# A change to a kernel

A Trainium2 kernel in Tile. Each change is traced through the code before it is run; then its result is given, and at the end why.

## The inputs

From the reference program:

~~~python
D_MODEL = 1024
BATCH = 1
SEQ = 256
DEPTH = 1
D_MIX = D_MODEL
C_CONV = D_MIX // 4
C_POOL = D_MIX // 4
C_ATTN = D_MIX - C_CONV - C_POOL
DIFF_HEADS = 4
DIFF_HEAD_DIM = C_ATTN // (2 * DIFF_HEADS)
CONV_WIDTH = 31
POOL_WINDOWS = (2, 4, 8, 16)
POOL_GROUP = C_POOL // len(POOL_WINDOWS)
N_IN = 2 * C_CONV + C_POOL + 3 * C_ATTN
N_EXPERT_GROUPS = 4
EXPERTS_PER_GROUP = 4
N_EXPERTS = N_EXPERT_GROUPS * EXPERTS_PER_GROUP
D_EXPERT = D_MODEL // 4
MOE_TOP_K = 2
ATTN_BLOCK = 128
NORM_EPS = 1e-6
CTX_LEN = 256
GRID_W = 64
CHUNK = 64
EPS = 1e-6
HG_DK = 128
HG_HEADS = D_MODEL // HG_DK
HG_DV = D_MODEL // HG_HEADS
HG_FDIM = HG_HEADS * HG_DK
HG_VDIM = HG_HEADS * HG_DV
ML_HEADS = 4
ML_DV = D_MODEL // ML_HEADS
ML_DK = ML_DV // 2
ML_QKDIM = ML_HEADS * ML_DK
ML_VDIM = ML_HEADS * ML_DV
CONV_W = 5
N_GROUPS = 4
EXPERTS_PER_GROUP_2 = 8
N_EXPERTS_2 = N_GROUPS * EXPERTS_PER_GROUP_2
TOP_K = 2
D_EXPERT_2 = 512
SEG_OFFSETS = tuple(int(o) for o in np.cumsum(SEG_SIZES))
def setup_inputs(seed=0):
    out = dict(first_inputs(seed))
    for name, value in second_inputs(seed + 1).items():
        if name != "x":
            out[name + "_2"] = value
    return out
def setup_inputs(seed=0):
    import zlib
    import numpy as np
    out = dict(_drawn_inputs(seed))
    spreads = {}
    factors = {'conv_b': 4.044,
     'conv_ln_g': 4.606,
     'conv_ln_b': 6.299,
     'conv_pw_b': 3.904,
     'pool_scale': 3.928,
     'q_norm_g': 4.39,
     'k_norm_g': 4.476,
     'router_g_b': 23.919,
     'router_e_b': 8.0,
     'ctx_2': 3.545,
     'b_ada_2': 3.578,
     'norm1_g_2': 8.0,
     'norm2_g_2': 5.136,
     'hg_lb_logits_2': 8.0,
     'hg_norm_g_2': 8.0,
     'ml_conv_b_2': 200.0,
     'ml_norm_g_2': 64.0,
     'b_group_2': 8.0,
     'b_router_2': 27.067,
     'final_norm_g_2': 22.105,
     'ml_conv_w_2': 3.903}
    for name, (base, spread) in spreads.items():
        noise = np.random.default_rng([zlib.crc32(name.encode()), seed]).standard_normal(out[name].shape)
        drawn = base * np.exp(spread * noise) if base else spread * noise
        out[name] = jnp.asarray(drawn.astype(out[name].dtype))
    for name, factor in factors.items():
        out[name] = (out[name] * factor).astype(out[name].dtype)
    return out
~~~

## The kernel

This version passes the check below. Parts that the changes do not touch are left out, as marked.

~~~python
import itertools
import math
from contextlib import ExitStack, nullcontext
import numpy as np
import concourse.bass as bass
import concourse.tile as tile
from concourse import mybir
F32 = mybir.dt.float32
F32R = mybir.dt.float32r
I32 = mybir.dt.int32
U8 = mybir.dt.uint8
AF = mybir.ActivationFunctionType
ALU = mybir.AluOpType
AX = mybir.AxisListType
PSUM = bass.MemoryType.PSUM
SP = mybir.EngineType.SP
T = 256
D = 1024
KD = 8
EPS = 1e-6
NEG = -1.0e30
BIG = 3.0e38
CAP = 64
NG = 19
NW = 10
NST = 4
ADA1 = 6
ADAR = 3
# ... lines 29 to 33 left out
PRE2 = 10
PRE1 = 8
MID = 5
NSPILL = 8
YA = 3
NPOOL = 10
TACT = 1
FILL = 2
AH = 4
ORD = 1
H1 = 1
LE = 3
LK = 3
SQ = 0
SA = 4
C_ID = 0
C_J = 128
C_IOTA = 256
C_SEL2 = C_IOTA + 64
C_E8 = C_SEL2 + 2
C_GD = C_E8 + 64
C_ED = C_GD + 4
C_EI = C_ED + 32
C_JI = C_EI + 32
C_N = C_JI + 8
C1_DM = C_N
C1_IC = C1_DM + 384
C_MB = C1_IC + 512
C_LT = C_MB + 1024
C_ONE = C_LT + 128
C1_N = C_ONE + 128
LEVELS = (1, 2, 4, 8, 16)
# ... lines 66 to 108 left out
def body(tc, I, cst_d, msk_d, out_d, tap=None, stop=None):
    with ExitStack() as es:
        _body(es, tc, I, cst_d, msk_d, out_d, tap or (lambda *a: None), stop)
def _body(es, tc, I, cst_d, msk_d, out_d, tap, stop):
    nc = tc.nc
    V, A, G, PE, SY = nc.vector, nc.scalar, nc.gpsimd, nc.tensor, nc.sync
    cp = es.enter_context(tc.tile_pool(name="cp", bufs=1))
    gp = es.enter_context(tc.tile_pool(name="gp", bufs=NG))
    sp = es.enter_context(tc.tile_pool(name="sp", bufs=2))
    pm = es.enter_context(tc.tile_pool(name="pm", bufs=4, space=PSUM))
    px = es.enter_context(tc.tile_pool(name="px", bufs=4, space=PSUM))
    def U(name, shape, dt=F32):
        return gp.tile([128] + shape, dt, tag="g8", name=name)
    def R2(name, dt=F32):
        t = U(name, [2, D], dt)
        return [t[:, i, :] for i in range(2)]
    def mm_ps(name, shape=(512,)):
        return pm.tile([128] + list(shape), F32, tag="mm", name=name)
    def ax_ps(name, shape=(512,)):
        return px.tile([128] + list(shape), F32, tag="aux", name=name)
    def S(name, shape, dt=F32, bufs=None):
        kw = {} if bufs is None else {"bufs": bufs}
        return sp.tile([128] + list(shape), dt, tag=name, name=name, **kw)
    def W(name, shape, dt=F32):
        return sp.tile([128] + list(shape), dt, tag="t2k", name=name, bufs=NW)
    t2 = {}
    def mm(out, lhsT, rhs, start, stop):
        t2["mm"] = PE.matmul(out, lhsT, rhs, start=start, stop=stop, skip_group_check=True)
        return t2["mm"]
    xr = R2("xr")
    for i in range(2):
        SY.dma_start(xr[i], I["x"][0, 128 * i:128 * i + 128, :])
    cst = cp.tile([128, C_N], F32, name="cst")
    A.dma_start(cst[:, 0:C_J], cst_d[:, 0:C_J])
    ident = cst[:, C_ID:C_ID + 128]
    jmat = cst[:, C_J:C_J + 128]
    lto = cp.tile([128, 256], F32R, name="lto")
    lt, ones1 = lto[:, 0:128], lto[:, 128:256]
    ones = ones1.bitcast(F32)
    def after(i):
        return tc.issue_after(i.ins if hasattr(i, "ins") and not hasattr(i, "engine") else i)
    def stage(st, items, eng):
        off, where = 0, []
        for ap in items:
            n = ap.shape[0]
            eng.dma_start(st[off:off + n, 0:ap.shape[1]], ap)
            where.append(off)
            off += n
        return where, off
    def rows(ap):
        return ap.rearrange("(k c) -> k c", c=128)
# ... lines 160 to 173 left out
    def by_four(name, ap):
        n = ap.shape[0] // 512
        t = cp.tile([128, 4 * n], F32, name=name)
        A.dma_start(t.rearrange("p (h k) -> p h k", k=4), ap.rearrange("(h p k) -> p h k", p=128, k=4))
        return t
    colG = cp.tile([128, 8], F32, name="colG")
    colA = cp.tile([128, 128], F32, name="colA")
    colB = cp.tile([128, 128], F32, name="colB")
    colC = cp.tile([128, 128], F32, name="colC")
    def to_cols(st, n, col):
        p = ax_ps("pcol")
        PE.transpose(p[:, :n], st[:n, :], ident[:n, :n])
        V.tensor_copy(col[:, :n], p[:, :n])
    to_cols(stG, nG, colG)
    (oFG, oCB, oLG, oLB, oPB, oPS, oSN, oCW, oQN, oKN) = wA
    def hk(t, k, a, b):
        return t[k // 4][:, k % 4, a:b] if isinstance(t, list) else t[:, k, a:b]
    def wload(ap, shape, name="w"):
        t = U(name, shape)
        SY.dma_start(t.rearrange("p (h k) n -> p h k n", h=2) if len(ap.shape) == 4 else t, ap)
        return t
    def piece(w, r0, nk, c0, n):
        hi = U("hi", [nk, n], F32R)
        lo = U("lo", [nk, n], F32R)
        for a in range(2):
            ks = slice(nk // 2 * a, nk // 2 * (a + 1))
            t = sp.tile([128, nk // 2, n], F32, tag="st4", name="w", bufs=NST)
            SY.dma_start(t, w[r0 + 64 * nk * a:r0 + 64 * nk * (a + 1), c0:c0 + n].rearrange("(k p) n -> p k n", p=128))
            t2["hi"] = A.activation(hi[:, ks], t, AF.Copy)
            t2["lo"] = V.tensor_tensor(lo[:, ks], t, hi[:, ks].bitcast(F32), op=ALU.subtract)
        return hi, lo
    class Jobs:
        def __init__(self, look):
            self.q, self.n, self.i, self.look, self.kept = [], 0, 0, look, {}
        def add(self, loads, run, first=None):
            self.q.append([loads, run, None, first])
        def ahead(self, n):
            while self.n < min(n, len(self.q)):
                j = self.q[self.n]
                j[2] = [f() for f in j[0]]
                self.n += 1
        def run(self, count):
            for _ in range(count):
                j = self.q[self.i]
                self.i += 1
                if j[3]:
                    j[3]()
                self.ahead(self.i + self.look)
                yield from j[1](*j[2])
        def ch(self, w, c0, h, n, evac):
            def run(pc):
                hi, lo = pc
                hT = h()
                for c in range(2):
                    p = mm_ps("pg")
                    for k in range(KD):
                        wh, wl = hi[:, k, 128 * c:128 * c + 128], lo[:, k, 128 * c:128 * c + 128]
                        mm(p[:, :n], wh, hk(hT[0], k, 0, n), k == 0, False)
                        mm(p[:, :n], wh, hk(hT[1], k, 0, n), False, False)
                        mm(p[:, :n], wl, hk(hT[0], k, 0, n), False, k == KD - 1)
                        if n == 512 and k == 3:
                            yield
                    evac(c, p)
                    yield
            self.add([lambda: piece(w, 0, KD, c0, 256)], run)
        def row32(self, w, c0, h, evac):
            def run(*pcs):
                ps = [mm_ps("pr") for _ in range(2)]
                for half in range(2):
                    for j in range(2):
                        for k in range(4):
                            kk = 4 * half + k
                            mm(ps[j], h()[:, kk, 128 * j:128 * j + 128], pcs[half][:, k, :], kk == 0, kk == KD - 1)
                        yield
                for j in range(2):
                    evac(j, ps[j])
            self.add([lambda half=half: wload(w[512 * half:512 * half + 512, c0:c0 + 512]
                                              .rearrange("(k p) n -> p k n", p=128), [4, 512])
                      for half in range(2)], run)
        def row(self, w, c0, h, tiles, evac, n=512, keep=None, reuse=None, more=None):
            def run(*pcs):
                if keep:
                    self.kept[keep] = pcs
                if reuse:
                    pcs = self.kept.pop(reuse)
                hT = h()
                per = KD // len(pcs)
                def part(p, t, half):
                    hi, lo = pcs[half]
                    for k in range(per):
                        kk = per * half + k
                        hh, hl = hk(hT[0], kk, t, t + 128), hk(hT[1], kk, t, t + 128)
                        mm(p[:, :n], hh, hi[:, k, :], kk == 0, False)
                        mm(p[:, :n], hh, lo[:, k, :], False, False)
                        mm(p[:, :n], hl, hi[:, k, :], False, kk == KD - 1)
                if len(pcs) > 1 and len(tiles) == 2:
                    ps = [mm_ps("pr") for _ in tiles]
                    for half in range(2):
                        for j, t in enumerate(tiles):
                            part(ps[j], t, half)
                            yield
                    for j in range(2):
                        evac(j, ps[j])
                else:
                    for j, t in enumerate(tiles):
                        p = mm_ps("pr")
                        for half in range(len(pcs)):
                            part(p, t, half)
                            if len(pcs) > 1:
                                yield
                        evac(j, p)
                        if len(pcs) == 1:
                            yield
# ... lines 287 to 289 left out
            elif n == 512:
                loads += [lambda half=half: piece(w, 512 * half, 4, c0, 512) for half in range(2)]
            else:
                loads.append(lambda: piece(w, 0, KD, c0, n))
            self.add(loads, run, more)
    def drain(g):
        for _ in g:
            pass
    def weave(main, sides, rate):
        due = 0.0
        sides = list(sides)
        for _ in main:
            due += rate
            while due >= 1.0 and sides:
                due -= 1.0
                g = sides.pop(0)
                try:
                    next(g)
                    sides.append(g)
                except StopIteration:
                    pass
        return sides
    def chain(*gens):
        for g in gens:
            yield from g
# ... lines 315 to 328 left out
    def rms_h(x, behind=None):
        ss = S("ssh", [2, 2])
        for n in range(2):
            for i in range(2):
                jk = sp.tile([128, 2, 512], F32, tag="st4", name="jh", bufs=NST)[:, 0, :]
                v = x[i][:, 512 * n:512 * n + 512]
                if i == n:
                    with after(behind) if behind and n else nullcontext():
                        A.activation(jk, v, AF.Square, accum_out=ss[:, n, i:i + 1])
                else:
# ... lines 339 to 343 left out
    def rms_r(x):
        jk = R2("rj")
        ss = S("ss", [2])
        A.activation(jk[0], x[0], AF.Square, accum_out=ss[:, 0:1])
        V.scalar_tensor_tensor(jk[1], x[1], 1.0, x[1], op0=ALU.mult, op1=ALU.mult, accum_out=ss[:, 1:2])
        m = S("ms", [2])
        V.tensor_scalar(m, ss, 1.0 / D, EPS, op0=ALU.mult, op1=ALU.add)
        return rsqrt(m, [2], "rr")
# ... lines 352 to 366 left out
    def diagonal(r):
        dg = W("rdg", [2, 128])
        for i in range(2):
            t2["rdg"] = V.tensor_scalar(dg[:, i], ident, r[:, i:i + 1], None, op0=ALU.mult)
        return dg
    def transpose_split(x, r, hi, lo, off, gcol, bcol=None, ps=None, dg=None):
        dg = dg or diagonal(r)
        for kk in range(4):
            p = (ps or ax_ps)("ptr", (2, 256))
            for j in range(2):
                k = 2 * kk + j
                for i in range(2):
                    mm(p[:, j, 128 * i:128 * i + 128], x[i][:, 128 * k:128 * k + 128], dg[:, i], True, True)
            for j in range(2):
                k = 2 * kk + j
                split_evac(hk(hi, k, off, off + 256), hk(lo, k, off, off + 256), p[:, j, :],
                           gcol[:, k:k + 1], None if bcol is None else bcol[:, k:k + 1], k % 2 == 1)
    class Router:
        def __init__(self, x, E, gw, gb, ew, eb, gcol, bcol, split=False):
            self.x, self.E, self.gcol = x, E, gcol
            self.xh = self.xl = self.hTm = None
            if split:
                self.xh = [sp.tile([128, 2, 512], F32R, tag="st4", name="xnh", bufs=NST)
# ... lines 390 to 397 left out
            A.dma_start(br[:, 4:4 + E], eb.partition_broadcast(128))
            self.ss = S("ssh", [2, 2])
            if bcol is not None:
                p = ax_ps("plb", (36,))
                for k in range(KD):
                    mm(p[:, 0:4 + E], bcol[:, k:k + 1].to_broadcast([128, 128]), wr[:, k, 0:4 + E], k == 0, k == KD - 1)
                V.tensor_tensor(br[:, 0:4 + E], br[:, 0:4 + E], p[:, 0:4 + E], op=ALU.add)
            self.p = []
        def half(self, n):
            if self.hTm is None:
                self.hTm = U("hTm", [KD, 256])
            x, hTm = self.x, self.hTm
            for i in range(2):
                jk = sp.tile([128, 2, 512], F32, tag="st4", name="jh", bufs=NST)[:, 0, :]
                v = x[i][:, 512 * n:512 * n + 512]
                if n == 0 and i == 0:
                    A.activation(jk, v, AF.Square, accum_out=self.ss[:, n, i:i + 1])
                else:
                    V.scalar_tensor_tensor(jk, v, 1.0, v, op0=ALU.mult, op1=ALU.mult, accum_out=self.ss[:, n, i:i + 1])
            for kk in (2 * n, 2 * n + 1):
                p = ax_ps("ptm", (2, 256))
                for j in range(2):
                    for i in range(2):
                        self.tr = PE.transpose(p[:, j, 128 * i:128 * i + 128],
                                               x[i][:, 128 * (2 * kk + j):128 * (2 * kk + j) + 128], ident)
                for j in range(2):
                    k = 2 * kk + j
                    ev = A.activation(hTm[:, k, :], p[:, j, :], AF.Copy, scale=self.gcol[:, k:k + 1])
            if n == 0:
                self.m = S("ms", [2])
                V.tensor_scalar(self.m, self.ss[:, 0], 1.0 / D, EPS, op0=ALU.mult, op1=ALU.add)
            if self.xh:
                for i in range(2):
                    with after(ev):
                        A.activation(self.part(self.xh[i], n), self.turned(i, n), AF.Copy)
                    if n == 0:
                        self.rest(i, n)
        @staticmethod
        def part(v, n):
            return v[:, 512 * n:512 * n + 512].rearrange("p (k c) -> p c k", k=4)
        def turned(self, i, n):
            return self.x[i][:, 512 * n:512 * n + 512].rearrange("p (c k) -> p c k", k=4)
        def rest(self, i, n):
            return V.tensor_tensor(self.part(self.xl[i], n), self.turned(i, n),
                                   self.part(self.xh[i].bitcast(F32), n), op=ALU.subtract)
        def logits(self, n):
            if not self.p:
                self.p = [mm_ps("plg", (36,)) for _ in range(2)]
            for k in range(4 * n, 4 * n + 4):
                for i in range(2):
                    self.last = mm(self.p[i][:, 0:4 + self.E], self.hTm[:, k, 128 * i:128 * i + 128], self.wr[:, k, 0:4 + self.E],
                                   k == 0, k == KD - 1)
        def end(self):
            V.scalar_tensor_tensor(self.m, self.ss[:, 1], 1.0 / D, self.m, op0=ALU.mult, op1=ALU.add)
            return rsqrt(self.m, [2], "rr")
    class Stream:
        def __init__(self, load, pairs, ends=False):
            self.ends = ends
            self.closing = 15 if ends else -1
            self.load, self.ap, self.t, self.n, self.at = load, {}, {}, 0, {}
            self.order = []
            for a, b in pairs:
                self.add_pair(a, b)
        def add_pair(self, a, b):
            p = len(self.ap)
            self.ap[p] = {k: (self.load(a, k), self.load(b, k)) for k in "gud"}
            keys = []
            for k in "gud":
                for i in range(len(self.ap[p][k][0])):
                    keys += [(p, k, 0, i), (p, k, 1, i)]
            g, u, d = ([q for q in keys if q[1] == k] for k in "gud")
            tail = self.order[len(self.order) - self.nd:] if self.order else []
            if p and self.n <= len(self.order) - len(tail):
# ... lines 471 to 473 left out
            self.nd = len(d)
        def ahead(self, n):
            while self.n < min(n, len(self.order)):
                p, k, s, i = self.order[self.n]
                ap, shape = self.ap[p][k][s][i]
                if self.ends and self.n == len(self.order) - 2:
                    two = [(U("w", shape), self.ap[p][k][q][i][0]) for q in range(2)]
                    for h in range(2):
                        for q, (t, ap) in enumerate(two):
                            SY.dma_start(t[:, h], ap[:, h])
                            self.t[(p, k, q, i)] = t
                    self.n += 2
                    continue
                self.t[self.order[self.n]] = wload(ap, shape)
                self.n += 1
        def take(self, p, k):
            n = len(self.ap[p][k][0])
            want = [q for q in self.order if q[0] == p and q[1] == k]
            self.ahead(max(self.order.index(q) for q in want) + 1 + (12 if n > 1 else 10))
            return [[self.t[(p, k, s, i)] for i in range(n)] for s in range(2)]
    def wsel(w, e):
        if isinstance(e, int):
            return w[0, e]
        return w[0, bass.ds(e, 1)].rearrange("a d f -> (a d) f")
    def load1(e, kind):
        w = wsel(I[{"g": "w_gate", "u": "w_up", "d": "w_down"}[kind]], e)
        if kind == "d":
            return [(w.rearrange("(p k) n -> p k n", p=128), [2, D])]
        return [(w.rearrange("(h p k) n -> p h k n", h=2, p=128), [KD, 256])]
    st1 = Stream(load1, [(2 * p, 2 * p + 1) for p in range(8)])
    def load2(e, kind):
        w = wsel(I[{"g": "w_gate_2", "u": "w_up_2", "d": "w_down_2"}[kind]], e)
        if kind == "d":
            wv = w.rearrange("(p k) n -> p k n", p=128)
            return [(wv[:, 2 * i:2 * i + 2, :], [2, D]) for i in range(2)]
        return [(w[512 * i:512 * i + 512].rearrange("(p k) n -> p k n", p=128), [4, 512]) for i in range(2)]
# ... lines 510 to 522 left out
    scp = cp.tile([128, KD, 32], F32, name="scp")
    ada = cp.tile([128, 48, 2], F32, name="ada")
    adaq = cp.tile([128, 16], F32, name="adaq")
    def param_cols():
        to_cols(stA, nA, colA)
        to_cols(stC, nC, colC)
        to_cols(stB, nB, colB)
        V.memset(scp, 0.0)
        sgc = S("sgc", [16], bufs=1)
        A.activation(sgc, colC[:, oC:oC + 16], AF.Sigmoid)
        V.tensor_tensor(scp[:, :, 0:2], colC[:, oC:oC + 16].rearrange("p (a k) -> p k a", a=2),
                        sgc.rearrange("p (a k) -> p k a", a=2), op=ALU.mult)
    def ada_job(jobs, b, step=False):
        def load(half):
            return wload(I["w_ada_2"][0][512 * half:512 * half + 512, 512 * b:512 * b + 512]
                         .rearrange("(k p) n -> p k n", p=128), [4, 512])
        def run(t0, t1):
            p = mm_ps("pada")
            for half, t in enumerate((t0, t1)):
                for j in range(4):
                    mm(p[32 * j:32 * j + 32, :], scp[:, 4 * half + j, :], t[:, j, :], half == 0, half == 1)
                if half == 0:
                    yield
            if step:
                yield
            pt = W("adap", [512])
            A.activation(pt, p, AF.Copy)
            q = mm_ps("pac", (4, 2))
            for c in range(4):
                mm(q[:, c], pt[:, 128 * c:128 * c + 128], sel2, True, True)
            V.tensor_tensor(ada[:, 4 * b:4 * b + 4, :], q,
                            colC[:, oBA + 4 * b:oBA + 4 * b + 4].unsqueeze(2).to_broadcast([128, 4, 2]), op=ALU.add)
            if 6 <= b < 10:
                q = mm_ps("paq", (4, 2))
                p4 = pt.rearrange("p (c k) -> p k c", k=4)
                for c in range(4):
                    mm(q[:, c], p4[:, c, :], sel2, True, True)
                V.tensor_tensor(adaq[:, 4 * b - 24:4 * b - 20], q[:, :, 0], baq[:, 4 * b - 24:4 * b - 20], op=ALU.add)
            yield
        jobs.add([lambda: load(0), lambda: load(1)], run)
    sel2 = cst[:, C_SEL2:C_SEL2 + 2]
    fgq = by_four("fgq", I["ffn_norm_g"][0])
    baq = by_four("baq", I["b_ada_2"][0, 3072:5120])
    n2q = by_four("n2q", I["norm2_g_2"][0])
    J1 = Jobs(2)
    w_in = I["w_in"][0]
    h1 = []
    mix = []
    x1 = []
    t1 = {}
    lam_init = 0.8 - 0.6 * math.exp(-0.3 * 0)
    def h1f():
        return h1
    for qi in range(2):
        J1.row(w_in, 768 + 512 * qi, h1f, (0, 128),
               lambda j, p, qi=qi: A.activation(t1["qk"][:, 2 * qi + j, :], p, AF.Copy))
    J1.ch(w_in, 256, h1f, 256, lambda c, p: A.activation(t1["sg1"][:, c, :], p[:, :256], AF.Sigmoid))
    J1.ch(w_in, 0, h1f, 256,
          lambda c, p: V.tensor_tensor(t1["upad"][:, c, 30:286], p[:, :256], t1["sg1"][:, c, :], op=ALU.mult))
    J1.row(w_in, 1792, h1f, (0, 128), lambda j, p: A.activation(t1["vv"][:, j, :], p, AF.Copy))
    J1.ch(w_in, 512, h1f, 256, lambda c, p: A.activation(t1["ppad"][:, c, 16:272], p[:, :256], AF.Copy))
    for b in range(ADA1):
        ada_job(J1, b)
    for n in range(2):
        J1.row32(I["w_out"][0], 512 * n, lambda: mix[0],
               lambda j, p, n=n: V.tensor_tensor(x1[j][:, 512 * n:512 * n + 512], p,
                                                 xr[j][:, 512 * n:512 * n + 512], op=ALU.add))
    for b in range(ADA1, ADA1 + ADAR):
        ada_job(J1, b, True)
    rx = rms_r(xr)
    h1 += [U("h1h", [KD, 256], F32R), U("h1l", [KD, 256], F32R)]
    rd = diagonal(rx)
    with after(t2["rdg"]):
        J1.ahead(1)
    transpose_split(xr, rx, h1[0], h1[1], 0, colG, dg=rd)
    A.dma_start(cst[:, C_J:C_N], cst_d[:, C_J:C_N])
    ltf = W("ltf", [256])
    A.dma_start(ltf, cst_d[:, C_LT:C1_N])
    J1.ahead(2)
    tap("h1", h1[0].bitcast(F32))
    mod1 = cp.tile([128, 2, KD], F32, name="mod1")
    sh1 = cp.tile([128, 2, KD], F32, name="sh1")
    hT = [[], []]
    def ctx_prep():
        V.tensor_scalar(mod1, ada[:, 8:16, :].rearrange("p k a -> p a k"), 1.0, None, op0=ALU.add)
        V.tensor_tensor(mod1, mod1, colB[:, oN1:oN1 + 8].unsqueeze(1).to_broadcast([128, 2, 8]), op=ALU.mult)
        V.tensor_copy(sh1, ada[:, 0:8, :].rearrange("p k a -> p a k"))
        for a in range(2):
            hT[a].extend(U("hT", [4, 512], F32R) for _ in range(2))
        xc = R2("xc")
        for i in range(2):
            SY.dma_start(xc[i], I["ctx_2"][0, 128 * i:128 * i + 128, :])
        transpose_split(xc, rms_r(xc), hT[0], hT[1], 256, mod1[:, 1, :], sh1[:, 1, :], ax_ps)
    qk = t1["qk"] = U("qk", [4, 512])
    drain(J1.run(2))
    param_cols()
    mix.append(U("mix", [KD, 256]))
    cv = U("cv", [7, 286])
    upad = t1["upad"] = cv[:, 0:2, :]
    V.memset(upad[:, :, 0:30], 0.0)
    sg1 = t1["sg1"] = cv[:, 2:4, 0:256]
    acc = cv[:, 4:6, 0:256]
    cb1 = U("cb1", [C_MB - C_N + 896])
# ... lines 626 to 640 left out
    def qk_chain():
# ... lines 642 to 645 left out
        V.tensor_reduce(ls, lp, op=ALU.add, axis=AX.X)
        A.activation(ls, ls, AF.Exp)
        V.tensor_tensor(lam, ls[:, 0:1], ls[:, 1:2], op=ALU.subtract)
        V.tensor_scalar(lam, lam, lam_init, None, op0=ALU.add)
        qsq = U("qsq", [32, 64])
        t1["qsq"] = qsq
        qkv = qk.rearrange("p a (g d) -> p (a g) d", d=64)
        A.activation(qsq, qkv, AF.Square)
        qs = S("qs", [32], bufs=1)
        V.tensor_reduce(qs, qsq, op=ALU.add, axis=AX.X)
        V.tensor_scalar(qs, qs, 1.0 / 64, EPS, op0=ALU.mult, op1=ALU.add)
        qr = rsqrt(qs, [32], "qr")
        V.tensor_tensor(qkv, qkv, qr.unsqueeze(2).to_broadcast([128, 32, 64]), op=ALU.mult)
        yield
        qkT = t1["qkT"] = U("qkT", [2, 4, 256])
        qg = S("qg", [1], bufs=1)
        V.tensor_scalar(qg, colA[:, oQN:oQN + 1], 0.125, None, op0=ALU.mult)
# ... lines 663 to 672 left out
    def TE(o, i, w):
        if TACT:
            A.activation(o, i, AF.Copy, scale=w)
        else:
            G.tensor_scalar(o, i, w, None, op0=ALU.mult)
    def conv_chain():
# ... lines 679 to 719 left out
        for co in range(2):
            p = ax_ps("ppw")
            for ci in range(2):
                mm(p[:, :256], pww[:, ci, 128 * co:128 * co + 128], acc[:, ci, :], ci == 0, ci == 1)
            A.activation(mix[0][:, co, :], p[:, :256], AF.Identity, bias=colA[:, oPB + co:oPB + co + 1])
        yield
    def pool_chain():
        ppad = t1["ppad"]
        u0 = ppad[:, 0:2, :]
        s2 = ppad[:, 2:4, :]
# ... lines 730 to 745 left out
        for c in range(2):
            p = ax_ps("ppl")
            mm(p[:, :256], pbd[:, c, :], dd[:, c, :], True, True)
            A.activation(mix[0][:, 2 + c, :], p[:, :256], AF.Copy, scale=colA[:, oPS + c:oPS + c + 1])
        yield
    def attn_head(hd):
        qkT, vv, osb = t1["qkT"], t1["vv"], t1["osb"]
        sl = 2.0 ** (-2 * (hd + 1))
        ex = [t1["ex"][hd // 2][:, hd % 2, m, 0:384] for m in range(2)]
        mx = S("mx", [4], bufs=4)
        zz = S("zz", [4], bufs=4)
# ... lines 757 to 790 left out
    def attn_end():
        osb, qsq = t1["osb"], t1["qsq"]
        tap("attn_o", osb)
        osv = osb.rearrange("p i (h d) -> p (i h) d", d=128)
# ... lines 795 to 797 left out
        V.tensor_reduce(os_, osq, op=ALU.add, axis=AX.X)
        V.tensor_scalar(os_, os_, 1.0 / 128, EPS, op0=ALU.mult, op1=ALU.add)
        orr = rsqrt(os_, [8], "or")
        V.tensor_tensor(osv, osv, orr.unsqueeze(2).to_broadcast([128, 8, 128]), op=ALU.mult)
# ... lines 802 to 804 left out
        for hh in range(2):
            p = ax_ps("poT", (2, 256))
            for j in range(2):
                for i in range(2):
                    hd = 2 * hh + j
                    PE.transpose(p[:, j, 128 * i:128 * i + 128], osb[:, i, 128 * hd:128 * hd + 128], ident)
            A.activation(mix[0][:, 4 + 2 * hh:6 + 2 * hh, :], p, AF.Copy, scale=sn)
            yield
    def both(*gens):
        gens = list(gens)
        while gens:
            for g in list(gens):
                try:
                    next(g)
                    yield
                except StopIteration:
                    gens.remove(g)
    weave(J1.run(2), [qk_chain()], 1.0)
    b1 = U("b1", [4, 512])
    vv = t1["vv"] = b1[:, 0:2, :]
    t1["osb"] = b1[:, 2:4, :]
    cvc = conv_chain()
    left = weave(J1.run(1), [cvc], 1.0)
    ppad = t1["ppad"] = U("ppad", [6, 288])
    V.memset(ppad[:, 0:2, 0:16], 0.0)
    drain(J1.run(1))
    t1["ex"] = [U("ex", [2, 2, 512]) for _ in range(2)]
    att = chain(both(*[attn_head(h) for h in range(4)]), attn_end())
    left = weave(J1.run(ADA1), [att, chain(cvc, pool_chain())], RATE1)
    drain(both(*left))
    ctx_prep()
    tap("mixT", mix[0])
    xt_ = R2("x1")
    x1 += xt_
    rt = Router(x1, 16, I["router_g_w"][0], I["router_g_b"][0], I["router_e_w"][0], I["router_e_b"][0],
                colA[:, oFG:oFG + 8], None, True)
    st1.ahead(PRE1)
    drain(J1.run(1))
    job = J1.run(1)
    next(job)
    next(job)
    with after(t2["mm"]):
        rt.half(0)
    with after(rt.tr):
        drain(job)
    rt.logits(0)
    rt.half(1)
    rt.logits(1)
    tap("x1", x1[0])
    if stop == "x1":
        return
    def moe(x, E, router, gcol, bcol, st, FE, n_static, mid=None, before_if=None, gain=None, idle=None):
        epg = E // 4
        NE = E + NSPILL
        lg = S("lg", [2, 36], bufs=1)
        r = router.end()
        plg = router.last
        xh, xl = router.xh, router.xl
        for i in range(2):
            V.scalar_tensor_tensor(lg[:, i, 0:4 + E], router.p[i][:, 0:4 + E], r[:, i:i + 1], router.br[:, 0:4 + E],
                                   op0=ALU.mult, op1=ALU.add)
        if idle:
            idle = idle()
            with after(plg):
                next(idle)
        y = [[ax_ps("py") for _ in range(2)] for _ in range(2)]
        if gain is not None:
            with after(plg):
                for n in range(YA):
                    mm(y[n // 2][n % 2], ident, x[n // 2][:, 512 * (n % 2):512 * (n % 2) + 512], True, False)
        def b3(a, n):
            return a.unsqueeze(2).to_broadcast([128, 2, n])
        def crow(o, n):
            return cst[:, o:o + n].unsqueeze(1).to_broadcast([128, 2, n])
        def first_max(v, n, order, nm):
            m = S(nm + "m", [2])
            V.tensor_reduce(m, v, op=ALU.max, axis=AX.X)
            oh = S(nm + "o", [2, n], bufs=1)
            V.tensor_tensor(oh, v, b3(m, n), op=ALU.is_equal)
            V.tensor_tensor(oh, oh, order, op=ALU.mult)
            c = S(nm + "c", [2])
            V.tensor_reduce(c, oh, op=ALU.max, axis=AX.X)
            V.tensor_tensor(oh, oh, b3(c, n), op=ALU.is_equal)
            return m, oh
# ... lines 889 to 892 left out
        V.tensor_tensor(gx, gl, b3(gm, 4), op=ALU.subtract)
        A.activation(gx, gx, AF.Exp)
        gpr = S("gpr", [2])
        V.tensor_scalar(goh, goh, 1.0, BIG, op0=ALU.subtract, op1=ALU.mult)
# ... lines 897 to 902 left out
        V.tensor_tensor(e2, m2, m1, op=ALU.subtract)
        A.activation(e2, e2, AF.Exp)
        M = S("Mr", [2, E], F32R, bufs=1)
# ... lines 906 to 912 left out
        if xl:
            with after(last_m):
                router.rest(0, 1)
        if gain is not None:
            with after(pos):
                for n in range(YA, 4):
                    mm(y[n // 2][n % 2], ident, x[n // 2][:, 512 * (n % 2):512 * (n % 2) + 512], True, False)
# ... lines 920 to 922 left out
        def weights(behind):
            with after(behind):
                V.tensor_reduce(gpr, gx, op=ALU.add, axis=AX.X)
            V.reciprocal(gpr, gpr)
            if xl is None:
                sm = S("sm", [2])
                with after(behind):
                    V.tensor_tensor(sm, router.m, r, op=ALU.mult)
                V.tensor_tensor(gpr, gpr, sm, op=ALU.mult)
            w1 = S("w1", [2])
            with after(behind):
                V.tensor_scalar(w1, e2, 1.0, None, op0=ALU.add)
            V.reciprocal(w1, w1)
# ... lines 936 to 940 left out
            if xl:
                V.tensor_copy(we3[:, :, 0:E // 2, 0:2], we[:, :, 0:E].rearrange("p i (a s) -> p i a s", s=2))
                with after(behind):
                    V.tensor_copy(we3[:, :, :, 2], b3(r, 20))
        we3 = S("we3", [2, 20, 3], bufs=1) if xl else None
        xts = {}
        NF = FE // 128
# ... lines 948 to 961 left out
            def eb_(a):
                return a.unsqueeze(1).to_broadcast([128, 8, E])
# ... lines 964 to 1000 left out
        def evict(xt, k, p, on_v):
            if on_v:
                if bcol is None:
                    V.tensor_scalar(xt, p, gcol[:, k:k + 1], None, op0=ALU.mult)
                else:
                    V.tensor_scalar(xt, p, gcol[:, k:k + 1], bcol[:, k:k + 1], op0=ALU.mult, op1=ALU.add)
            elif bcol is None:
                A.activation(xt, p, AF.Copy, scale=gcol[:, k:k + 1])
            else:
                A.activation(xt, p, AF.Identity, scale=gcol[:, k:k + 1], bias=bcol[:, k:k + 1])
        def dispatch(e0, n, xt=None, d=None, late=None):
# ... lines 1012 to 1014 left out
            if xt is None:
                b = (e0 // n) % 2
                if b not in xts:
                    xts[b] = (U("XT", [KD, 256]) if xl else
                              sp.tile([128, KD, 128], F32, tag="st4", name="XT", bufs=NST))
# ... lines 1020 to 1059 left out
            def back():
                p = mm_ps("pgt", (n // 2, 256))
                for a in range(n // 2):
                    for i in range(2):
                        PE.transpose(p[:, a, 128 * i:128 * i + 128], das[a][i], ident)
                if xl:
                    V.tensor_copy(gt, p)
                else:
                    V.tensor_scalar(gt, p, 0.0, None, op0=ALU.is_gt)
                if xl is None:
                    scales()
# ... lines 1071 to 1077 left out
        def up_to(o, ws, xt, off):
            for k in range(KD):
                for s in range(2):
                    pc = ws[s]
                    per = KD // len(pc)
                    mm(o[64 * s:64 * s + 64, :], xt[:, k, off + 64 * s:off + 64 * s + 64], pc[k // per][:, k % per, :],
                       k == 0, k == KD - 1)
        def gate(w, xt, off, rs):
# ... lines 1086 to 1088 left out
            else:
                outs = [mm_ps("pgg"), None]
            with after(t2["mm"]):
                up_to(outs[0], w, xt, off)
            sg = W("sgm", [FE])
# ... lines 1094 to 1100 left out
        def up(w, xt, off, sg, o, wcol):
            o = mm_ps("pgu") if o is None else o
            with after(t2["mm"]):
                up_to(o, w, xt, off)
            act = W("act", [FE])
            V.scalar_tensor_tensor(act.rearrange("p (f c) -> p c f", f=NF), sg.rearrange("p (c f) -> p c f", f=NF), wcol,
                                   o.rearrange("p (c f) -> p c f", f=NF), op0=ALU.mult, op1=ALU.mult)
            return act
        def turn(act):
            p = mm_ps("pactT", (NF, 128))
            with after(t2["mm"]):
                for f in range(NF):
                    tr = PE.transpose(p[:, f, :], act[:, 128 * f:128 * f + 128], ident)
            t2["mm"] = tr
            aT = W("actT", [NF, 128])
            A.activation(aT, p, AF.Copy)
            return aT
        def down(dn, aT):
            parts = []
            for n in range(2):
                q = mm_ps("pdn")
                with after(t2["mm"]) if n == 0 else nullcontext():
                  for f in range(NF):
                    for s in range(2):
# ... lines 1125 to 1137 left out
        def combine(parts, gt, first, final):
            with after(t2["mm"]):
                for n in range(2):
                    for m in range(2):
                        for i in range(2):
                            mm(y[i][n], gt[:, 128 * i:128 * i + 128], parts[n][m], first and m == 0, final and m == 1)
        def ex(e):
            if e < E:
                return e
            j = e - E
            return nc.values_load(ei[0:1, j:j + 1], engines=[SP], min_val=0, max_val=E - 1,
                                  skip_runtime_bounds_check_because="a sum over one-hot rows of expert numbers below E")
# ... lines 1150 to 1153 left out
        if xl:
            with after(t2["dd"]):
                router.rest(1, 1)
        weights(t2["dd"])
        nxt = dispatch(0, step, d=d, late=late)
        with after(t2["dd"]):
            ei = spill()
        act = None
        def first():
            late.pop()()
            if idle:
                with after(t2["mm"]):
                    drain(idle)
        def lower(turned=None):
            p, a, gt = act
            aT = turned or turn(a)
            return down(st.take(p, "d"), aT), gt, p == 0 and gain is None, p == last - 1
        for qi, e0 in enumerate(quads):
            n = min(step, E + n_static - e0)
            xt, gt, ws, rs = nxt
            for a in range(n // 2):
# ... lines 1175 to 1193 left out
                if a == n // 2 - 1 and qi + 1 < len(quads):
                    nn = min(step, E + n_static - e0 - step)
                    d = places(e0 + step, nn)
                    if parts:
                        combine(*parts)
                    with after(t2["mm"]):
                        nxt = dispatch(e0 + step, nn, d=d)
                elif parts:
                    combine(*parts)
        with after(t2["mm"]):
            tc.mark_branch_hint_location("spill%d" % E, "LikelyTaken", engines=[mybir.EngineType.PE])
        combine(*lower(last_t if st.closing > 0 else None))
# ... lines 1206 to 1209 left out
        held = []
        load = st.load
        def nest(j):
            if j >= NSPILL:
                return
            with tc.If(ns > j, label="spill%d" % E if j == n_static else None):
                if not held:
                    held.append(U("XTs", [KD, 256]))
# ... lines 1218 to 1240 left out
    def hTf():
        return hT
    def brow(c0, n=512, src=None):
        t = W("brow", [n])
        SY.dma_start(t, (b_in if src is None else src)[c0:c0 + n].partition_broadcast(128))
        return t
    def mv_jobs():
        for part in range(2):
            for n in range(2):
                def ev(j, p, n=n, part=part):
                    V.tensor_tensor(t2["mv"][part][:, j, 2 * n:2 * n + 2, 0:256], p.rearrange("p (h d) -> p h d", h=2),
                                    t2["mvb", n].rearrange("p (h d) -> p h d", h=2), op=ALU.add)
                if part == 0:
                    J2.row(w2, 6144 + 512 * n, hTf, toks[0:2], ev, keep=("mv", n),
                           more=lambda n=n: t2.__setitem__(("mvb", n), brow(6144 + 512 * n)))
                else:
                    J2.row(w2, 6144 + 512 * n, hTf, toks[2:4], ev, reuse=("mv", n))
    def ml_qk_jobs(a):
        def ev(kind):
            def f(c, p):
                pre = t2["pre", a]
                b = colB[:, oBM + 4 * kind + 2 * a + c:oBM + 4 * kind + 2 * a + c + 1]
                A.activation(pre[:, c, kind, 2:258].rearrange("p (c r) -> p c r", r=4),
                             p[:, 0:256].rearrange("p (r c) -> p c r", r=4), AF.Identity, bias=b)
                if kind:
                    A.activation(pre[:, c, 2, 2:258], p[:, 256:512], AF.Identity, bias=b)
            return f
        J2.ch(w2, 5120 + 256 * a, hTf, 256, ev(0))
        J2.ch(w2, 5632 + 256 * a, hTf, 512, ev(1))
    def gla_jobs(g):
        def ev_q(c, p):
            t = W("qsig", [256])
            b = colB[:, oBI + 2 * g + c:oBI + 2 * g + c + 1]
            A.activation(t, p[:, 0:256], AF.Sigmoid, bias=b)
            V.scalar_tensor_tensor(t2["Q", g][:, 2, c, :], p[:, 0:256], b, t, op0=ALU.add, op1=ALU.mult)
        def ev_f(d):
            def f(c, p):
                j = 8 + 8 * d + 2 * g + c
                h = 2 * g + c
                pv = p.rearrange("p (a t) -> p a t", a=2)
                F, K = t2["F", g][:, d, :, c, :], t2["K", g][:, d, :, c, :]
                A.activation(F, pv, AF.Sigmoid, bias=colB[:, oBI + j:oBI + j + 1])
                A.activation(K, pv, AF.Sigmoid, scale=-1.0, bias=nbi[:, j:j + 1])
                V.tensor_scalar(F, F, omlb[:, d, h:h + 1], lbc[:, d, h:h + 1], op0=ALU.mult, op1=ALU.add)
            return f
        return [lambda: J2.ch(w2, 256 * g, hTf, 256, ev_q),
                lambda: J2.ch(w2, 1024 + 256 * g, hTf, 512, ev_f(0)),
                lambda: J2.ch(w2, 2048 + 256 * g, hTf, 512, ev_f(1))]
    def gla_v_job(g):
        def ev(j, p):
            assert t2["lv", g] >= 2
            V.tensor_tensor(t2["Q", g][:, 2:4].rearrange("p a c t -> p (a c) t")[:, j, :], p[:, 0:256], t2["vb", g],
                            op=ALU.add)
            t2["v", g] = j == 3
        J2.row(w2, 3072 + 256 * g, hTf, (0, 128, 256, 384), ev, n=256,
               more=lambda: t2.__setitem__(("vb", g), brow(3072 + 256 * g, 256)))
    def gate_jobs(g, c0, ob, dst, silu=False):
        def ev(c, p):
            b = colC[:, ob + 2 * g + c:ob + 2 * g + c + 1]
            oc = dst(g)[:, c, :]
            A.activation(oc, p[:, 0:256], AF.Sigmoid, bias=b)
            if silu:
                V.scalar_tensor_tensor(oc, p[:, 0:256], b, oc, op0=ALU.add, op1=ALU.mult)
        J2.ch(w2, c0 + 256 * g, hTf, 256, ev)
# ... lines 1305 to 1321 left out
    def wpb_jobs(g):
        def dst(g):
            if ("s12", g) not in t2:
                t2["s12", g] = W("s12", [2, 256])
            return t2["s12", g]
        gate_jobs(g, 9232, oB10 + 16, dst)
        J2.ch(I["w_branch_b_2"][0], 256 * g, lambda: t2["yb"], 256,
              lambda c, p: V.tensor_tensor(t2["ybp"][:, 2 * g + c, :], p[:, 0:256], t2["s12", g][:, c, :], op=ALU.mult))
    def wpa_job(g):
        def ev(c, p):
            k = 2 * g + c
            o = W("yo", [256])
            yT = t2["yT"]
            V.tensor_tensor(o, p[:, 0:256], t2["s11"][:, k, :], op=ALU.mult)
            V.tensor_tensor(o, o, t2["ybp"][:, k, :], op=ALU.add)
            A.activation(yT[0][:, k, :], o, AF.Copy)
            V.tensor_tensor(yT[1][:, k, :], o, yT[0][:, k, :].bitcast(F32), op=ALU.subtract)
        J2.ch(I["w_branch_a_2"][0], 256 * g, lambda: t2["ya"], 256, ev)
    def wout_job(n):
        def ev(j, p):
            o = t2["x2"][j][:, 512 * n:512 * n + 512]
            t = W("xo", [512])
            V.tensor_tensor(t, p, t2["g1", n], op=ALU.mult)
            V.tensor_tensor(o, o, t, op=ALU.add)
        J2.row(I["w_out_2"][0], 512 * n, lambda: t2["yT"], (0, 128), ev)
    def s4_dst(g):
        return t2["s4"][:, 2 * g:2 * g + 2, :]
    def s11_dst(g):
        return t2["s11"][:, 2 * g:2 * g + 2, :]
# ... lines 1351 to 1384 left out
    def first_ada():
        g = J1.run(ADAR)
        for _ in range(3 * ADAR - 1):
            next(g)
        yield
        drain(g)
    y = moe(x1, 16, rt, fgq, None, st1, 256, 2, None, lambda: J2.ahead(1), idle=first_ada)
    x2 = x1
    for i in range(2):
        for n in range(2):
            V.tensor_tensor(x2[i][:, 512 * n:512 * n + 512], x1[i][:, 512 * n:512 * n + 512], y[i][n], op=ALU.add)
    tap("x2_0", x2[0])
    tap("x2_1", x2[1])
# ... lines 1398 to 1408 left out
    msk = cp.tile([128, 2, 5, 16], U8, name="msk")
    mskf = U("mskf", [2, 5, 16])
    A.dma_start(mskf, msk_d.rearrange("p (d l t) -> p d l t", d=2, l=5))
    V.tensor_copy(msk, mskf)
    drain(J2.run(2))
    lbl = colB[:, oLBL:oLBL + 32].rearrange("p (d e k) -> p d e k", d=2, e=2)
    lbm = S("lbm", [2, 8], bufs=1)
    V.tensor_tensor(lbm, lbl[:, :, 0, :], lbl[:, :, 1, :], op=ALU.max)
    lbe = S("lbe", [2, 2, 8], bufs=1)
    V.tensor_tensor(lbe, lbl, lbm.unsqueeze(2).to_broadcast([128, 2, 2, 8]), op=ALU.subtract)
# ... lines 1419 to 1421 left out
    lbc = cp.tile([128, 2, 8], F32, name="lbc")
    omlb = cp.tile([128, 2, 8], F32, name="omlb")
    V.tensor_tensor(lbc, lbe[:, :, 0, :], lbm, op=ALU.mult)
    V.tensor_scalar(omlb, lbc, -1.0, 1.0, op0=ALU.mult, op1=ALU.add)
    nbi = cp.tile([128, 24], F32, name="nbi")
# ... lines 1427 to 1469 left out
        V.tensor_scalar(lz, la, 2.0, None, op0=ALU.add)
        V.reciprocal(lz, lz)
        V.tensor_tensor(la, la, lz, op=ALU.mult)
        V.tensor_tensor(lz, la, la, op=ALU.mult)
# ... lines 1474 to 1479 left out
        V.scalar_tensor_tensor(ll, ll, 1.0, la, op0=ALU.add, op1=ALU.mult)
        V.tensor_scalar(ll, ll, 2.0, None, op0=ALU.mult)
        V.scalar_tensor_tensor(lf, lf, 0.0, ll, op0=ALU.min, op1=ALU.subtract)
# ... lines 1483 to 1486 left out
        V.tensor_tensor(li, li, bl, op=ALU.subtract)
# ... lines 1488 to 1497 left out
        def natural(o, i, c0, c1, add=None):
            o = o[:, 256:512].rearrange("p (r c) -> p c r", r=4)[:, c0:c1, :]
            i = i[:, 256:512].rearrange("p (c r) -> p c r", r=4)[:, c0:c1, :]
            if add is None:
                V.tensor_copy(o, i)
            else:
                V.tensor_scalar(o, i, add, None, op0=ALU.add)
# ... lines 1505 to 1534 left out
    def ml_pre(a):
        pre = t2["pre", a] = U("mpre", [2, 3, 260])
        V.memset(pre[:, :, :, 0:2], 0.0)
        V.memset(pre[:, :, :, 258:260], 0.0)
# ... lines 1539 to 1616 left out
    def ml_sq(h):
        for t in range(2):
            jk = W("hjk", [256])
            A.activation(jk, t2["hrow"][t][:, 256 * h:256 * h + 256], AF.Square, accum_out=h8[:, t, h:h + 1])
    def ml_end():
        hrow = t2["hrow"]
        ml_sq(3)
        tap("hrow0", hrow[0])
        tap("hrow1", hrow[1])
        V.tensor_scalar(h8, h8, 1.0 / 256, EPS, op0=ALU.mult, op1=ALU.add)
        r8 = rsqrt(h8, [2, 4], "r8")
        for t in range(2):
            hv = hrow[t].rearrange("p (h d) -> p h d", d=256)
            V.tensor_tensor(hv, hv, r8[:, t, :].unsqueeze(2).to_broadcast([128, 4, 256]), op=ALU.mult)
        yield
    def pair_ap(v, off, dims):
        return bass.AP(v.tensor, v.offset + off, [list(v.ap[0])] + [list(x) for x in dims])
    def gla_core(g):
        K, Q, F = t2["K", g], t2["Q", g], t2["F", g]
# ... lines 1636 to 1748 left out
    def gla_tiles(g):
        t2["K", g] = U("Kg", [2, 2, 2, 256])
        t2["Q", g] = U("Qg", [4, 2, 256])
        t2["F", g] = U("Fg", [2, 2, 2, 256])
    def bcast_row(cols, n, t):
        p = mm_ps("pbr")
        for k in range(4):
            mm(p[:, 128 * k:128 * k + 128], cols[:, 4 * n + k:4 * n + k + 1].to_broadcast([128, 128]), ident, True, True)
        A.activation(t, p, AF.Copy)
        return t
    e8 = cst[:, C_E8:C_E8 + 64].rearrange("p (h e) -> p h e", h=8)
    id8 = cp.tile([128, 40], F32R, name="id8")
    V.tensor_copy(id8, ident[:, 0:40])
    st8 = cp.tile([128, 256], F32, name="st8")[0:40]
    V.memset(st8, 1.0)
    drain(J2.run(2))
    gch = gate_chain()
    ml_pre(0)
# ... lines 1767 to 1775 left out
    for s in left:
        drain(s)
    cur = gla_core(0)
    for g in range(3):
# ... lines 1780 to 1785 left out
        if g == 0:
            sides = weave(itertools.islice(jobs, LE), sides, 1.0)
            drain(ml_end())
        for s in weave(jobs, sides, RATE4):
            drain(s)
        cur = gla_core(g + 1)
    t2["s11"] = U("s11", [KD, 256])
    for s in weave(J2.run(len(ada_a) + 5 - FILL), [cur], RATE5):
        drain(s)
    s4 = t2["s4"]
    ro = rsqrt(st8, [256], "ro", 40)
# ... lines 1797 to 1799 left out
    V.tensor_tensor(rol[0:40], ro, roh[0:40].bitcast(F32), op=ALU.subtract)
    drain(J2.run(FILL + len(ada_b)))
    J2.ahead(J2.i + AH)
    es2 = ExitStack()
    if ORD:
        es2.enter_context(after(t2["hi"]))
        es2.enter_context(after(t2["lo"]))
    for n in range(2):
        t2["g1", n] = bcast_row(ada[:, 16:24, 0], n, W("brw", [512]))
# ... lines 1809 to 1822 left out
    mod2 = cp.tile([128, KD], F32, name="mod2")
    V.scalar_tensor_tensor(mod2, ada[:, 32:40, 0], 1.0, colB[:, oN2:oN2 + 8], op0=ALU.add, op1=ALU.mult)
    sh2 = cp.tile([128, KD], F32, name="sh2")
    V.tensor_copy(sh2, ada[:, 24:32, 0])
    mod2q = cp.tile([128, KD], F32, name="mod2q")
# ... lines 1828 to 1830 left out
    for q in range(4):
        if q == SQ:
            st2.ahead(SA)
        drain(J2.run(1))
    x3 = x2
    rt = Router(x3, 32, I["w_group_2"][0], I["b_group_2"][0], I["w_router_2"][0], I["b_router_2"][0], mod2, sh2)
    drain(J2.run(1))
    st2.ahead(PRE2)
    job = J2.run(1)
# ... lines 1840 to 1850 left out
    gf = [sp.tile([128, 2, 512], F32, tag="st4", name=nm, bufs=NST) for nm in ("g2", "fg")]
    G.dma_start(gf[1].rearrange("p a b -> p (a b)"), I["final_norm_g_2"].partition_broadcast(128))
    def last_ada():
        for n in range(2):
            bcast_row(ada[:, 40:48, 0], n, gf[0][:, n, :])
        yield
# ... lines 1857 to 1872 left out
def kernel(**inputs):
# ... lines 1874 to 1876 left out
    arrays, I = {}, {}
    def put(name, a):
        a = np.ascontiguousarray(a)
        arrays[name] = a
        return nc.dram_tensor(name, a.shape, mybir.dt.from_np(a.dtype), kind="ExternalInput").ap()
    for name, a in inputs.items():
        I[name] = put("in_%s_dram" % name, a)
    c, m = _consts()
    cst, msk = put("shape_consts", c), put("shape_masks", m)
    out = nc.dram_tensor("out_0_dram", (1, T, D), F32, kind="ExternalOutput").ap()
# ... lines 1887 to 1891 left out
~~~

## The check

Each version is built for the chip and then run in the instruction-level simulator with its race detector on. The run must end, and the outputs must be finite and agree with the reference within bounds. A version can fail by a data race, a semaphore race, a deadlock, NaN or inf, wrong values, a read of memory that it has not written, or a refusal by the build. The simulator fills memory that was never written with NaN and refuses most reads of bytes that still belong to an earlier tile. Tile gives a tile its slot at its first write; tiles of one tag take their slots in the order in which the code first writes them, while other ready work may be reordered; a deadlock over slots is found when the kernel is built.

## Change 1, to the kernel above

~~~diff
--- before.py
+++ after.py
@@ -431,7 +431,7 @@
                     with after(ev):
                         A.activation(self.part(self.xh[i], n), self.turned(i, n), AF.Copy)
                     if n == 0:
-                        self.rest(i, n)
+                        t1["rest"] = self.rest(i, n)
         @staticmethod
         def part(v, n):
             return v[:, 512 * n:512 * n + 512].rearrange("p (k c) -> p c k", k=4)
@@ -583,10 +583,11 @@
     J1.ch(w_in, 512, h1f, 256, lambda c, p: A.activation(t1["ppad"][:, c, 16:272], p[:, :256], AF.Copy))
     for b in range(ADA1):
         ada_job(J1, b)
+    def x1_add(j, p, n):
+        with after(t1["rest"]) if n else nullcontext():
+            V.tensor_tensor(x1[j][:, 512 * n:512 * n + 512], p, xr[j][:, 512 * n:512 * n + 512], op=ALU.add)
     for n in range(2):
-        J1.row32(I["w_out"][0], 512 * n, lambda: mix[0],
-               lambda j, p, n=n: V.tensor_tensor(x1[j][:, 512 * n:512 * n + 512], p,
-                                                 xr[j][:, 512 * n:512 * n + 512], op=ALU.add))
+        J1.row32(I["w_out"][0], 512 * n, lambda: mix[0], lambda j, p, n=n: x1_add(j, p, n))
     for b in range(ADA1, ADA1 + ADAR):
         ada_job(J1, b, True)
     rx = rms_r(xr)
@@ -846,7 +847,8 @@
     with after(t2["mm"]):
         rt.half(0)
     with after(rt.tr):
-        drain(job)
+        next(job)
+    drain(job)
     rt.logits(0)
     rt.half(1)
     rt.logits(1)
~~~

### Trace

1. Hunks.
- `half`: `t1["rest"]` now holds the instruction from `self.rest(i, n)`, last set at i=1, n=0. No buffer changes.
- `x1_add`: the two n=1 adds (VectorE, reading `p` and `xr`, writing `x1`) are traced inside `after(t1["rest"])`. The n=0 adds get `nullcontext`.
- Tail: only one `next(job)` remains inside `after(rt.tr)`. The rest of `job` is outside it.

2. Is `t1["rest"]` set before its first use? `drain(J1.run(1))` runs n=0, which takes `nullcontext`. For n=1, `row32` yields four times: (half 0, j 0), (0,1), (1,0), (1,1). Two `next(job)` calls stop after (0,1). `rt.half(0)` then sets the key, because `split` is True. The third `next` does (1,0); the drain does (1,1) and both `evac` calls. The key exists, and `self.rest` returns its instruction.

3. Can the freed matmuls of (1,1) go wrong? They are kk 4..7 on `ps[1]`, with start False. They follow kk 0..3 through the same tile, and `ps[0]` is another PSUM tile. No `start` of another group enters that bank. Their earlier position on TensorE leaves the sum the same. The adds read `ps` after the stop matmul through data dependencies, so no race appears here.

4. Does the new VectorE edge close a cycle by data? The n=1 adds wait for `rest(1, 0)`. It reads `x[1][:, 0:512]` and `xh[1]`, part 0. That part is an ACT copy behind `ev`; `ev` reads `ptm`, which is transposed from columns 0..511. None of these needs columns 512..1023 of `x1`. By data alone there is no cycle. Slots remain to be checked.

5. Which slots does the chain to `rest(1, 0)` need? `ev` first writes `hTm`, a `g8` tile. `rest` first writes `self.xl`, whose allocation is left out. It spans 1024 columns for each of two row tiles, 8 KiB together. `t2k` tiles hold [512], so a half does not fit. `st4` has NST = 4: `xh` holds two until `moe`, so two `xl` tiles there would leave none for the `jh` tiles of `half(1)`. That leaves `g8` as the likely home, through `R2(name, dt)`, whose `dt` argument no printed call of `R2` uses.

6. Count `g8` (NG = 19) when `rest(0, 0)` wants its slot.
- `xr`: 1. Its last readers are the n=1 adds.
- `x1`: 1.
- `hT`: 2 × 2 = 4, written by `ctx_prep` and needed by the later J2 jobs.
- `st1.ahead(PRE1)`: 8 tiles, each one `wload`.
- J1 look-ahead: jobs 0..5, ada 6..11, `row32` 12 and 13, ada 14..16. Starting job 13 sets i=14 and calls `ahead(16)`, so jobs 14 and 15 are loaded, 2 tiles each: 4. They run in `first_ada`, inside `moe`.
- `hTm`: 1, read by `logits`, including n=1.
The sum is 1+1+4+8+4+1 = 19. `xl` is the twentieth.

7. Could other tiles free a slot? `mix` and the two `w_out` halves end with the n=1 matmuls. Those need only `rt.tr` at most, so they free and are already outside the count. The tiles of `st1` wait for `moe`. `hT` waits for J2. The ada tiles wait for `first_ada`, whose matmuls are traced inside `after(plg)`, behind the last `logits` matmul, which needs the n=1 columns of `x1`. `x1` itself lives on as `x2`. Only `xr` can free.

8. How did the passing code get through? Its n=1 adds had no VectorE edge to `rest`; their matmuls stood behind `rt.tr`, which needs neither `hTm` nor `xl`. The adds ran, `xr` was released, and `xl` took that slot: 1+4+8+4+1+1 = 19, exactly NG. That exact fit agrees with one `g8` tile for `xl`.

9. Follow the new version. `rest(0, 0)` needs a slot for `xl`, which needs the release of `xr`. That release needs both n=1 adds, which must issue behind `rest(1, 0)`. `rest(1, 0)` writes the same `xl` tile, which has no slot. The ring closes on every schedule, since first writes within a tag keep code order and no other `g8` holder can end.

10. Weighing: values, PSUM use and key lookup hold. The slot cycle through `xr`, the n=1 adds, `rest` and `xl` is met first, while the build schedules. The one unprinted fact is where `xl` is allocated; sizes and the exact count point to `g8`. The forecast is a deadlock over slots found at build.

Verdict before the run: it deadlocks (chance of passing: 10 in 100).

### Result

The version deadlocked.

~~~text
DeadlockException: Deadlock detected!
Tile wr_8215 (needed by I-8216, InstDMACopy from kernel.py::394) is waiting for a slot of tag 'wr' (without tag= or offset=, a tile's tag is its name) of pool 'sp' (bufs=1); all of that tag's slots are held by wr_1227.
Tile br_8218 (needed by I-8219, InstDMACopy from kernel.py::397) is waiting for a slot of tag 'br' (without tag= or offset=, a tile's tag is its name) of pool 'sp' (bufs=1); all of that tag's slots are held by br_1230.
Tile xnl_1225 (needed by I-1309, InstTensorTensor from kernel.py::441) is waiting for a slot of tag 'g8' of pool 'gp' (bufs=19); all of that tag's slots are held by hT_1140, hT_1141, hT_1142, hT_1143, hTm_1226, w_1234, w_1236, w_1238, w_1240, w_1242, w_1244, w_1246, w_1248, w_1250, w_1252, w_1274, w_1276, x1_1222, xr_70.
If the tiles on a line above must be live at the same time, raise bufs= for their tag or give some of them another tag.
  line 1889, in kernel: with tile.TileContext(nc) as tc:
~~~

## Trying a fix

Steps 6 and 9 found this fault: `xnl_1225` is the twentieth `g8` tile, and `xr_70` cannot end. The `wr` and `br` lines follow from it. `PRE1 = 8` supplies eight of the twelve held `w` tiles; one fewer leaves a slot and keeps the new edge.

~~~diff
--- before.py
+++ after.py
@@ -33,5 +33,5 @@
 RATE5 = 1.0
 PRE2 = 10
-PRE1 = 8
+PRE1 = 7
 MID = 5
 NSPILL = 8
~~~

After the `w_out` matmuls end, `xr`, `x1`, four `hT`, seven expert tiles, four ada tiles and `hTm` make 18, so `xnl` is the nineteenth. The `rest` instructions run, then the n=1 adds, then `xr` ends. The eighth expert tile comes later through `take`. Its later place in the order of first writes is the risk, with left-out lines in `moe`, but no earlier tile then needs more slots than before. Chance of passing: 88 in 100.

The patched version passed the check.

The pass confirms that one `g8` tile fewer before `xnl` opens the ring, with the `rest` edge and the freed matmuls both kept. The patched version was not run on a chip. The patch cures the fault for the check and gives up one expert tile of look-ahead. The fit is exactly 19, so no slot is spare. That the eighth tile comes through `take` rests on left-out lines of `moe`.

## Why change 1 failed

The rule is in the stated check: a tile gets its slot at its first write, so a full tag must first lose a holder, and `gp` has `bufs=NG`, which is 19. An ordering edge counts in that wait like a data dependency. Before the change the same count of 20 passed, because the n=1 adds had no edge to `rest` and released `xr` first.

On a chip. The build stops while the instructions are being ordered, so no program exists and nothing reaches a chip.

The trace in hindsight. The forecast was right. Steps 6 to 9 decided it: the count matches the holders that the message lists, and step 9's ring is the reported one. Step 5 rested on a left-out line, the allocation of `xl`, and inferred `g8` from sizes, from `NST = 4` and from the `dt` argument of `R2`. The result settles the tag. Steps 3 and 4 hold: the matmuls freed from `after(rt.tr)` stay freed in the patched version, which passes, and the data alone has no cycle. The `wr` and `br` waits were not foreseen; they are consequences. The run of the patched version showed no second fault.

To carry over. When an ordering edge puts the last reader of a tile behind an instruction that needs another tile of the same tag to have its slot, count the live tiles of that tag at the first write of that other tile, look-ahead loads included. If all the slots are then held, and the only one that could free is that of the tile which the delayed instruction reads, the order is a deadlock.
